# A change to a kernel

A Trainium2 kernel in Tile for eight cores. Each change is traced through the code before it is run; then its result is given, and at the end why.

## The inputs

From the reference program:

~~~python
D_MODEL = 2048
BATCH = 1
SEQ = 256
DEPTH = 2
RET_HEADS = 4
RET_HEAD_DIM = D_MODEL // 8
RET_V_DIM = D_MODEL // 8
RET_W = RET_HEADS * RET_HEAD_DIM
RET_VW = RET_HEADS * RET_V_DIM
RET_CHUNK = 128
ROPE_BASE = 10000.0
LRU_W = D_MODEL // 2
LRU_BLOCKS = 8
LRU_BW = LRU_W // LRU_BLOCKS
LRU_CONV = 4
LRU_C = 8.0
MOBA_HEADS = 16
MOBA_HEAD_DIM = D_MODEL // MOBA_HEADS
MOBA_W = MOBA_HEADS * MOBA_HEAD_DIM
MOBA_BLOCK = 256
MOBA_TOPK = 3
MOBA_QCHUNK = 32
REL_BUCKETS = 32
REL_MAX_DIST = 128
D_FF = 11 * D_MODEL // 4
FFN_CONV = 3
EPS = 1e-6
EV_IN = 3 * RET_W + RET_VW + 2 * LRU_W
EV_CAT = RET_VW + LRU_W
OD_IN = 3 * MOBA_W
kernel_name = "hybrid_retention_rglru_moba_convffn"
_drawn_inputs = setup_float32
def setup_float32(seed: int = 0) -> dict:
    key = jax.random.key(0)
    ks = jax.random.split(key, 24)
    ne = (DEPTH + 1) // 2
    no = DEPTH // 2
    f32 = jnp.float32
    def nrm(k, shape, fan):
        return jax.random.normal(k, shape, f32) * (fan ** -0.5)
    def gain(k, shape):
        return 1.0 + 0.02 * jax.random.normal(k, shape, f32)
    def small(k, shape):
        return 0.01 * jax.random.normal(k, shape, f32)
    u = jax.random.uniform(ks[11], (ne, LRU_W), f32, minval=0.9, maxval=0.999)
    p = u ** (1.0 / LRU_C)
    lam = jnp.log(p) - jnp.log1p(-p)
    return {
        "x": jax.random.normal(ks[0], (BATCH, SEQ, D_MODEL), f32),
        "norm_mix": gain(ks[1], (DEPTH, D_MODEL)),
        "norm_ffn": gain(ks[2], (DEPTH, D_MODEL)),
        "ev_w_in": nrm(ks[3], (ne, D_MODEL, EV_IN), D_MODEL),
        "ret_norm": gain(ks[4], (ne, RET_VW)),
        "lru_conv_w": nrm(ks[5], (ne, LRU_CONV, LRU_W), LRU_CONV),
        "lru_conv_b": small(ks[6], (ne, LRU_W)),
        "lru_w_a": nrm(ks[7], (ne, LRU_BLOCKS, LRU_BW, LRU_BW), LRU_BW),
        "lru_b_a": small(ks[8], (ne, LRU_W)),
        "lru_w_i": nrm(ks[9], (ne, LRU_BLOCKS, LRU_BW, LRU_BW), LRU_BW),
        "lru_b_i": small(ks[10], (ne, LRU_W)),
        "lru_lambda": lam,
        "ev_w_out": nrm(ks[12], (ne, EV_CAT, D_MODEL), EV_CAT),
        "od_w_in": nrm(ks[13], (no, D_MODEL, OD_IN), D_MODEL),
        "q_norm": gain(ks[14], (no, MOBA_HEAD_DIM)),
        "k_norm": gain(ks[15], (no, MOBA_HEAD_DIM)),
        "od_w_out": nrm(ks[16], (no, MOBA_W, D_MODEL), MOBA_W),
        "rel_bias": 0.1 * jax.random.normal(ks[17], (REL_BUCKETS, MOBA_HEADS), f32),
        "ffn_w_up": nrm(ks[18], (DEPTH, D_MODEL, 2 * D_FF), D_MODEL),
        "ffn_conv_w": nrm(ks[19], (DEPTH, FFN_CONV, 2 * D_FF), FFN_CONV),
        "ffn_conv_b": small(ks[20], (DEPTH, 2 * D_FF)),
        "ffn_w_down": nrm(ks[21], (DEPTH, D_FF, D_MODEL), D_FF),
    }
def setup_float32(seed=0):
    import zlib
    import numpy as np
    out = dict(_drawn_inputs(seed))
    spreads = {}
    factors = {'norm_ffn': 2.71,
     'ret_norm': 6.013,
     'lru_conv_b': 2.689,
     'lru_b_a': 64.0,
     'lru_b_i': 54.247,
     'q_norm': 8.0,
     'k_norm': 8.0,
     'rel_bias': 26.333,
     'ffn_conv_b': 5.542}
    for name, (base, spread) in spreads.items():
        noise = np.random.default_rng([zlib.crc32(name.encode()), seed]).standard_normal(out[name].shape)
        drawn = base * np.exp(spread * noise) if base else spread * noise
        out[name] = __import__('jax').numpy.asarray(drawn.astype(out[name].dtype))
    for name, factor in factors.items():
        out[name] = (out[name] * factor).astype(out[name].dtype)
    return out
def setup_inputs():
    return {k: jnp.asarray(v).astype(jnp.bfloat16) for k, v in setup_float32(0).items()}
~~~

## The kernel

This version passes the check below. Parts that the changes do not touch are left out, as marked.

~~~python
import math
import numpy as np
import ml_dtypes
import concourse.bass as bass
from concourse import mybir
BF = mybir.dt.bfloat16
F16 = mybir.dt.float16
F32 = mybir.dt.float32
ALU = mybir.AluOpType
ACT = mybir.ActivationFunctionType
AX = mybir.AxisListType
EPS = 1e-6
# ... lines 13 to 23 left out
def _constants():
# ... lines 25 to 29 left out
    trig = np.ascontiguousarray(np.stack([cos, sin], 1)).astype(np.float16)
# ... lines 31 to 48 left out
def kernel(tc, ins, outs):
# ... lines 50 to 59 left out
    rr_d = nc.dram_tensor("rr_scratch", [2, 384], BF)
    pid = nc.partition_id()
    V, S, P, T, SP = nc.vector, nc.scalar, nc.gpsimd, nc.tensor, nc.sync
    import contextlib
    es = contextlib.ExitStack()
    with es:
        cp = es.enter_context(tc.sbuf_pool(name="const", bufs=1))
        wp = es.enter_context(tc.sbuf_pool(name="wts", bufs=1))
        bp = es.enter_context(tc.sbuf_pool(name="bufs", bufs=1))
        sp = es.enter_context(tc.sbuf_pool(name="work", bufs=2))
        pm = es.enter_context(tc.psum_pool(name="pm", bufs=5))
        pa = es.enter_context(tc.psum_pool(name="pa", bufs=3))
        def ct(shape, dt, name):
            return cp.tile(shape, dt, name=name, tag=name)
        def bt(shape, dt, tag):
            return bp.tile(shape, dt, name=tag, tag=tag)
        groups_ = {}
        for g_, names in {
            "s05": "cv0 cv1 cv2 cv3 gel vtail xch ta tb th gls gx vt sq2",
            "h05": "sqx qn dg2 fo",
            "h25": "sT",
            "b1k": "aa tz t1 uu x2 sq4 pr pT kk qx vz rr2 qg",
            "b2k": "qs lg rn tr rq",
            "rcx": "ssq0 s8 mx sm",
        }.items():
            for nm in names.split():
                groups_[nm] = g_
        nbufs = {"s05": 8, "h05": 4, "h25": 2, "b1k": 6, "b2k": 3, "rcx": 6}
        def wk(shape, dt, tag):
            g_ = groups_.get(tag, tag)
            return sp.tile(shape, dt, name=tag, tag=g_, bufs=nbufs.get(g_, 2))
        def mm_ps(shape, dt=F32):
            return pm.tile(shape, dt, name="mm", tag="mm")
        def ax_ps(shape, dt=F32):
            return pa.tile(shape, dt, name="ax", tag="ax")
        bulk = []
        def bulk_dma(depth=3, **kw):
            ins_ = SP.dma_start(**kw)
            if len(bulk) >= depth:
                tc.add_manual_dep(ins_.ins, bulk[-depth].ins.name,
                                  mybir.DependencyInfo(mybir.DependencyClass.Sync, mybir.DependencyReason.DATA),
                                  reason="pace bulk loads")
            bulk.append(ins_)
            return ins_
        rows = ct([128, 128], BF, "rows")
        V.memset(rows[:], 0.0)
        S.dma_start(out=rows[0:16, :], in_=ins["norm_mix"][0, :].rearrange("(a b) -> a b", b=128))
        xtok = []
        idb = ct([128, 256], BF, "idb")
        S.dma_start(out=idb[:], in_=idb_d[:, :])
# ... lines 110 to 115 left out
        S.dma_start(out=idf[:], in_=idf_d[:, :])
# ... lines 117 to 120 left out
        role, hh = pid % 2, pid // 2
        col0 = [hh * 256 + 1024 * g_ + role * dr for g_, dr in enumerate((4096, 4096, 1024))]
        trig = bt([128, 2, 256], F16, "tabs")
        pcc = ct([128, 257], F32, "pcc")
        lwai = ct([128, 2, 2, 128], BF, "lwai")
        idh = ct([128, 128], F16, "idh")
        xsl = bt([128, 2, 256], BF, "xsl")
        for g_ in range(3):
# ... lines 129 to 160 left out
        for gv in range(2):
# ... lines 162 to 173 left out
        P.dma_start(out=rel[0:32, :], in_=ins["rel_bias"][:, :])
        oneh = wk([33, 384], BF, "pr")
        P.dma_start(out=oneh[:], in_=oneh_d[:, :])
        oneb = ct([128, 385], BF, "oneb")
        V.memset(oneb[:, 0:128], 1.0 / 128)
        V.memset(oneb[:, 128:129], 1.0 / 2048)
        V.memset(oneb[:, 129:257], 1.0 / 256)
        V.memset(oneb[:, 257:385], 1.0)
        epsc = ct([128, 1], F32, "epsc")
        V.memset(epsc[:], EPS)
        cols = ct([128, 128], F32, "cols")
        tp = ax_ps([128, 128], BF)
        T.transpose(tp[:, 0:16], rows[0:16, :], idb[0:16, 0:16])
        V.tensor_copy(cols[:, 0:16], tp[:, 0:16])
        mhalf = ct([128, 4], F32, "mhalf")
        V.memset(mhalf[:], -0.5)
        def rsq(dst, src, w):
# ... lines 191 to 204 stand in the diff
            for hb in range(2):
                ps = mm_ps([128, 8, 128], BF)
                for j in range(8):
                    k = 8 * hb + j
                    T.transpose(ps[:, j, :], xtok[n][:, 128 * k:128 * k + 128], idb[:, 0:128])
                V.tensor_tensor(out=xg[:, 8 * hb:8 * hb + 8, :], in0=ps[:],
                                in1=cols[:, 8 * hb:8 * hb + 8].unsqueeze(2).to_broadcast([128, 8, 128]), op=ALU.mult)
            xg0.append(xg)
            junk = bt([128, 2048], BF, "hr11")
            ssq = wk([128, 1], F32, "ssq0")
            S.activation(out=junk[:], in_=xtok[n][:], func=ACT.Square, scale=1.0 / math.sqrt(2048.0), accum_out=ssq[:])
            S.activation(out=ssq[:], in_=ssq[:], func=ACT.Ln, bias=epsc[:])
            S.activation(out=ssq[:], in_=ssq[:], func=ACT.Exp, scale=-0.5)
            ps = ax_ps([128, 128])
            T.matmul(ps[:], lhsT=ssq[:].to_broadcast([128, 128]), rhs=idf[:], start=True, stop=True)
            rb = wk([128, 128], F32, f"rb{n}")
            S.copy(rb[:], ps[:])
            st0.append(rb)
        def C(j):
            return cols[:, j:j + 1]
        def load_out(src, tag):
            t = wp.tile([128, 16, 256], BF, name=tag, tag="wout")
# ... lines 227 to 244 stand in the diff
            for q in range(4):
                t = wp.tile([128, 2, 6, 256], BF, name=f"wdn{q}", tag=f"wdn{q}")
                for R in range(2):
                    bulk_dma(out=t[:, R, 0:5, :], in_=src[2 * q + R, 0:640, :].rearrange("(j p) c -> p j c", p=128))
                    P.memset(t[64:128, R, 5, :], 0.0)
                    bulk_dma(out=t[0:64, R, 5, :], in_=src[2 * q + R, 640:704, :])
                ts.append(t)
            return ts
        def load_in1():
            src = ins["od_w_in"][0].rearrange("(k p) (g c) -> p k g c", p=128, c=2048)
            ts = []
            for q in range(4):
                t = wp.tile([128, 4, 3, 256], BF, name=f"win1{q}", tag=f"win{q}")
                for g in range(3):
                    bulk_dma(out=t[:, :, g, :], in_=src[:, 4 * q:4 * q + 4, g, bass.ds(pid * 256, 256)])
# ... lines 260 to 266 stand in the diff
            S.activation(out=sq[:], in_=xres[:, n], func=ACT.Square)
            V.tensor_tensor(out=pay[:, 0:256].rearrange("p (a t) -> p a t", a=2), in0=xres[:, n],
                            in1=cols2[:, gcol:gcol + 2].unsqueeze(2).to_broadcast([128, 2, 128]), op=ALU.mult)
            return pay, sq
        def x_send(cc, sem, pre, every):
            pay, sq = pre
            ps = ax_ps([128, 1])
            for j in range(2):
                T.matmul(ps[:], lhsT=sq[:, j, :], rhs=oneb[:, 128:129], start=(j == 0), stop=(j == 1))
            S.copy(pay[:, 256:258].bitcast(F32), ps[:])
            inc = cc.remote_dma_broadcast_einops(every[:].bitcast(F32), pay[:].bitcast(F32), remote_sem=sem, repeat="R p f -> S p R f")
            cc.wait_inc(sem, inc, acquire=[every[:]])
        def adv(g, n=None):
            while n is None or n > 0:
                if next(g, None) is None:
                    return
                n = None if n is None else n - 1
# ... lines 284 to 290 stand in the diff
        hidA = [bt([128, 3, 128], BF, f"hida{n}") for n in range(2)]
        hidB = [bt([128, 3, 128], BF, f"hidb{n}") for n in range(2)]
        for n in range(2):
            V.memset(hidB[n][64:128, 2, :], 0.0)
        usb, last_gelu = [], []
        def ffn_up(l, n, gi, every, st, cc, sems, recv):
            wup = wup_l[l]
            groups = [[0, 5, 1, 6], [2, 7, 3, 8], [4, 9, 10]]
            hs = [hidA[n], hidB[n]]
            grp = groups[gi]
            ps = mm_ps([128, 4, 128])
            for s, ft in enumerate(grp):
                for k in range(16):
# ... lines 304 to 310 stand in the diff
                    V.tensor_tensor(out=usn(n, grp[s:s + w_]), in0=ps[:, s:s + w_, :],
                                    in1=rb[:].unsqueeze(1).to_broadcast([128, w_, 128]), op=ALU.mult)
            cvs = {}
            for s, ft in enumerate(grp):
                c = wk([128, 128], F32, f"cv{s}")
                if ft < 5:
                    wc = [5 * (3 * l + k) + ft for k in range(3)]
                    bc = 66 + 5 * l + ft
                elif ft < 10:
# ... lines 320 to 326 left out
                S.activation(out=c[:], in_=usb[0][:, sl, o + 2:o + 130], func=ACT.Identity,
                             scale=cols2[:, wc[2]:wc[2] + 1], bias=cols2[:, bc:bc + 1])
# ... lines 329 to 343 left out
            if gi == 1 or gi == 2:
                i = gi - 1
                inc = cc.remote_dma_broadcast_einops(recv[i][:], hs[i][:].rearrange("p a t -> p (a t)"), remote_sem=sems[i], repeat="R p f -> S p R f")
                cc.wait_inc(sems[i], inc, acquire=[recv[i][:]])
        slot = {ft: i for i, ft in enumerate([0, 5, 1, 6, 2, 7, 3, 8, 4, 9, 10])}
# ... lines 349 to 351 left out
        def ffn_down(l, recv, ps):
            wdn = wdn_l[l]
            first = True
            for i in range(2):
                for R in range(8):
                    for j in range(3):
                        jj = 3 * i + j
                        last = i == 1 and R == 7 and j == 2
                        for f in range(2):
                            bank_mm(ps[:, f, :], wdn[R // 2][:, R % 2, jj, 128 * f:128 * f + 128],
                                    recv[i][:, R, 128 * j:128 * j + 128], first, last)
                            first = False
# ... lines 364 to 370 stand in the diff
        h_r = [[bt([128, 8, 384], BF, f"hr{n}{i}") for i in range(2)] for n in range(2)]
        es.enter_context(tc.manual_schedule(engines={mybir.EngineType.PE}))
        with tc.collective(replica_groups=GROUPS, sems=12,
                           shared_outs=[t[:] for t in (*cat_r, *lru_r, *x_r, *x2_r, *h_r[0], *h_r[1])]) as cc:
# ... lines 375 to 382 stand in the diff
            state = bt([128, 2, 256], F16, "state")
            lrp = bt([128, 2, 2, 128], F16, "sgp")
            V.memset(lrp[:], 0.0)
# ... lines 386 to 394 stand in the diff
            rbs = [st0[n][:].unsqueeze(1).to_broadcast([128, 2, 128]) for n in range(2)]
            qk = [wk([128, 2, 2, 128], F16, "qk") for n in range(2)]
            xcl, gls, tri = (xg0[i // 2][:, 16 + 4 * (i % 2):20 + 4 * (i % 2), :].rearrange("p (b h) t -> p b (h t)", b=2) for i in range(3))
            project(0, 0)
            cols2 = ct([128, 128], F32, "cols2")
            tp = ax_ps([128, 128], BF)
            T.transpose(tp[:, 0:34], rows[0:34, :], idb[0:34, 0:34])
            V.tensor_copy(cols[:, 16:34], tp[:, 16:34])
            dv = ct([128, 12], F32, "dv")
            V.tensor_scalar(out=dv[:, 0:2], in0=cols[:, 16:18], scalar1=0.5, scalar2=None, op0=ALU.mult)
            lt = ct([128, 8], F32, "lt")
            lam = cols[:, 32:34]
            V.scalar_tensor_tensor(out=lt[:, 0:2], in0=lam, scalar=-1.0, in1=lam, op0=ALU.mult, op1=ALU.max)
            S.activation(out=lt[:, 2:4], in_=lt[:, 0:2], func=ACT.Exp, scale=-1.0)
            S.activation(out=lt[:, 4:6], in_=lt[:, 2:4], func=ACT.Ln, bias=1.0)
            V.tensor_scalar(out=lt[:, 6:8], in0=lam, scalar1=-1.0, scalar2=0.0, op0=ALU.mult, op1=ALU.max)
            V.tensor_tensor(out=lt[:, 4:6], in0=lt[:, 4:6], in1=lt[:, 6:8], op=ALU.add)
            V.tensor_scalar(out=dv[:, 2:4], in0=lt[:, 4:6], scalar1=-4.0, scalar2=None, op0=ALU.mult)
            V.tensor_scalar(out=dv[:, 4:6], in0=lt[:, 4:6], scalar1=4.0, scalar2=None, op0=ALU.mult)
            dgs = bt([128, 14, 128], F16, "bias")
            V.tensor_tensor(out=dgs[:], in0=idf[:].unsqueeze(1).to_broadcast([128, 14, 128]),
# ... lines 416 to 424 stand in the diff
                    o = 128 * n
                    V.tensor_tensor(out=xl[:, :, 3 + o:131 + o], in0=psA[n][:, 0:2, :], in1=rbs[n], op=ALU.mult)
                for n in range(2):
                    o = 128 * n
                    xcp = ax_ps([128, 2, 128])
                    for b in range(2):
                        T.matmul(xcp[:, b, :], lhsT=dgs[:, 8 + b, :], rhs=oneb[:, 257:385], start=True, stop=False)
                        for k in range(4):
                            T.matmul(xcp[:, b, :], lhsT=dgs[:, 2 * k + b, :], rhs=xl[:, b, o + k:o + k + 128], start=False, stop=(k == 3))
# ... lines 434 to 443 left out
                for b in range(2):
                    S.activation(out=aa[:, b, :], in_=trr[:, b, :], func=ACT.Exp, scale=dv[:, 2 + b:3 + b], bias=dv[:, 2 + b:3 + b])
                V.tensor_tensor(out=t1, in0=aa, in1=aa, op=ALU.mult)
                for b in range(2):
                    S.activation(out=tz[:, b, :], in_=trr[:, b, :], func=ACT.Tanh, scale=dv[:, 4 + b:5 + b], bias=dv[:, 4 + b:5 + b])
                V.scalar_tensor_tensor(out=uu, in0=tri, scalar=1.0, in1=xcl, op0=ALU.add, op1=ALU.mult)
                V.scalar_tensor_tensor(out=t1, in0=t1, scalar=1.0, in1=tz, op0=ALU.add, op1=ALU.mult)
                S.activation(out=t1, in_=t1, func=ACT.Sqrt, scale=0.25)
                V.tensor_tensor(out=uu, in0=uu, in1=t1, op=ALU.mult)
                for b in range(2):
                    V.tensor_tensor_scan(out=hst[:, b, :], data0=aa[:, b, :], data1=uu[:, b, :], initial=0.0, op0=ALU.mult, op1=ALU.add)
            for g_ in (1, 2):
                for n in range(2):
# ... lines 457 to 479 stand in the diff
                    V.scalar_tensor_tensor(out=lrp[:, n], in0=hst[:, :, o:o + 128], scalar=0.5, in1=gls[:, :, o:o + 128], op0=ALU.mult, op1=ALU.mult)
            for n in range(2):
                inc = cc.remote_dma_broadcast_einops(lru_r[n][:].bitcast(F32), lrp[:, n].rearrange("p a t -> p (a t)").bitcast(F32),
# ... lines 483 to 550 stand in the diff
            for n in range(2):
                for j in range(2):
                    T.transpose(tp[:, 2 * n + j, :], xsl[:, n, 128 * j:128 * j + 128], idb[:, 0:128])
            V.tensor_copy(xres[:].rearrange("p a b t -> p (a b) t"), tp[:])
            wdn_l[0] = load_down(0)
            win1 = load_in1()
            pso = [mm_ps([128, 2, 128]) for n in range(2)]
            for n in range(2):
                for r in range(4):
                    for b in range(2):
                        for f in range(2):
                            bank_mm(pso[n][:, f, :], wout0[:, 8 + 2 * r + b, 128 * f:128 * f + 128], lru_r[n][:, 2 * r + 1, 128 * b:128 * b + 128],
                                    r == 0 and b == 0 and f == 0, False)
            pre = []
            for n in range(2):
                cr = cat_r[n]
                rn = wk([128, 4, 256], F16, "rn")
                V.tensor_tensor(out=rn[:], in0=cr[:, 0::2, :], in1=cr[:, 1::2, :], op=ALU.mult)
                for k in range(8):
                    for f in range(2):
                        bank_mm(pso[n][:, f, :], wout0[:, k, 128 * f:128 * f + 128], rn[:, k // 2, 128 * (k % 2):128 * (k % 2) + 128], False, k == 7)
                add_res(n, pso[n])
                pre.append(x_pre(n, 90))
            for n in range(2):
                x_send(cc, sem[2 + n], pre[n], x_r[n])
            rps = ax_ps([2, 384])
# ... lines 577 to 586 stand in the diff
            st = [[], []]
            def up(l, n, gi):
                return ffn_up(l, n, gi, x_r[n], st[n], cc, sem[4 + 2 * n:6 + 2 * n], h_r[n])
# ... lines 590 to 606 stand in the diff
            g = ffn_down(0, h_r[1], psd)
            adv(g, 24)
            x_send(cc, sem[8], pre[0], x2_r[0])
            adv(g)
            wdn_l[1] = load_down(1)
            add_res(1, psd)
            pre.append(x_pre(1, 88))
            kT = bt([128, 2, 256], F16, "xl")
            vtok = bt([128, 2, 256], F16, "state")
            att = [{}, {}]
            def in_proj(n):
                ev, a = x2_r[n], att[n]
                a["ps"] = mm_ps([128, 4, 128])
# ... lines 620 to 634 left out
                V.tensor_tensor(out=qs[:], in0=a["ps"][:], in1=a["rb"][:].unsqueeze(1).to_broadcast([128, 4, 128]), op=ALU.mult)
# ... lines 636 to 638 left out
            def qk_norm(n):
                a, o = att[n], 128 * n
                sps = ax_ps([128, 4, 128])
                T.matmul(sps[:].rearrange("p h t -> p (h t)"), lhsT=oneb[:, 0:128], rhs=a["sq"][:].rearrange("p h t -> p (h t)"), start=True, stop=True)
                rq = wk([128, 4, 128], F32, "rq")
                S.activation(out=rq[:], in_=sps[:], func=ACT.Ln, bias=epsc[:])
                S.activation(out=rq[:], in_=rq[:], func=ACT.Exp, scale=-0.5)
                qn = wk([128, 2, 128], F16, "qn")
                qs = a["qs"]
                V.scalar_tensor_tensor(out=qn[:], in0=qs[:, 0:2, :], scalar=dv[:, 6:7], in1=rq[:, 0:2, :], op0=ALU.mult, op1=ALU.mult)
                V.scalar_tensor_tensor(out=kT[:, :, o:o + 128], in0=qs[:, 2:4, :], scalar=cols2[:, 95:96], in1=rq[:, 2:4, :], op0=ALU.mult, op1=ALU.mult)
                a["qn"] = qn
            def scores(n):
# ... lines 652 to 665 left out
                dg2 = wk([128, 2, 128], F16, "dg2")
# ... lines 667 to 669 left out
            def probs(n):
                a = att[n]
                tps2 = ax_ps([128, 2, n + 1, 128])
                for h in range(2):
                    for b in range(n + 1):
                        T.matmul(tps2[:, h, b, :], lhsT=a["pr"][:, h, 128 * b:128 * b + 128], rhs=a["dg2"][:, h, :], start=True, stop=True)
                pT = wk([128, 2, 2, 128], F16, "pT")
                S.copy(pT[:, :, 0:n + 1, :], tps2[:])
                a["pT"] = pT
            def weigh(n):
                a = att[n]
                ops = ax_ps([128, 2, 128])
                for h in range(2):
                    for b in range(n + 1):
                        T.matmul(ops[:, h, :], lhsT=vtok[:, b, 128 * h:128 * h + 128], rhs=a["pT"][:, h, b, :], start=(b == 0), stop=(b == n))
                pay = wk([128, 2, 128], F16, "payc")
                V.tensor_copy(pay[:], ops[:])
                return pay
            def send_att(cc, sem, n, pay):
                inc = cc.remote_dma_broadcast_einops(cat_r[n][:].bitcast(F32), pay[:].rearrange("p h t -> p (h t)").bitcast(F32),
# ... lines 690 to 727 stand in the diff
                cr = cat_r[n]
                for k in range(16):
                    for f in range(2):
                        bank_mm(ps[:, f, :], wout1[:, k, 128 * f:128 * f + 128], cr[:, k // 2, 128 * (k % 2):128 * (k % 2) + 128], k == 0 and f == 0, k == 15)
                        yield 1
            def to_token(n):
                xp = ax_ps([128, 2, 128])
                for j in range(2):
                    T.transpose(xp[:, j, :], xres[:, n, j, :], idf[:])
                S.copy(xtk[:, n].rearrange("p (a f) -> p a f", a=2), xp[:])
            pso = mm_ps([128, 2, 128])
# ... lines 739 to 743 left out
            pre = [x_pre(0, 92)]
            send_att(cc, sem, 1, weigh(1))
            x_send(cc, sem[2], pre[0], x_r[0])
            to_token(0)
            pso = mm_ps([128, 2, 128])
            adv(out_proj(1, pso))
            add_res(1, pso)
            pre.append(x_pre(1, 92))
            st = [[], []]
            def up(l, n, gi):
                return ffn_up(l, n, gi, x_r[n], st[n], cc, sem[4 + 2 * n:6 + 2 * n], h_r[n])
            g = up(1, 0, 0)
            adv(g, 18)
# ... lines 757 to 770 stand in the diff
                wdn = wdn_l[1]
                ps = mm_ps([128, 256])
                first = True
                for i in range(2):
                    for R in range(8):
                        for j in range(3):
                            T.matmul(ps[:], lhsT=h_r[n][i][:, R, 128 * j:128 * j + 128], rhs=wdn[R // 2][:, R % 2, 3 * i + j, :],
                                     start=first, stop=(i == 1 and R == 7 and j == 2))
                            first = False
                fo = wk([128, 256], BF, "fo")
                V.tensor_tensor(out=fo[:], in0=ps[:], in1=xtk[:, n], op=ALU.add)
                inc = cc.remote_dma_broadcast_einops(fin[n][:], fo[:], remote_sem=sem[8 + n], repeat="R p f -> S p R f")
                cc.wait_inc(sem[8 + n], inc, acquire=[fin[n][:]])
                SP.dma_start(out=out[0, 128 * n:128 * n + 128, :], in_=fin[n][:].rearrange("p r f -> p (r f)"))
~~~

## The check

Each version is built for the chip and then run in the instruction-level simulator with its race detector on. The run must end, and the outputs must be finite and agree with the reference within bounds. A version can fail by a data race, a semaphore race, a deadlock, NaN or inf, wrong values, a read of memory that it has not written, or a refusal by the build. The simulator fills memory that was never written with NaN and refuses most reads of bytes that still belong to an earlier tile. Tile gives a tile its slot at its first write; tiles of one tag take their slots in the order in which the code first writes them, while other ready work may be reordered; a deadlock over slots is found when the kernel is built.

## Change 1, to the kernel above

~~~diff
--- before.py
+++ after.py
@@ -191,14 +191,12 @@
             tmp = wk([128, w], F32, "mx")
             V.tensor_scalar(out=tmp[:], in0=src, scalar1=EPS, scalar2=None, op0=ALU.add)
             P.tensor_tensor(out=dst, in0=tmp[:], in1=mhalf[:, 0:w], op=ALU.pow)
-        def rstd_bc(ssq_col, tag):
-            rc = wk([128, 1], F32, "rc" + tag[-1])
-            rsq(rc[:], ssq_col, 1)
+        def rstd_bc(rc, tag):
             ps = ax_ps([128, 128])
             T.matmul(ps[:], lhsT=rc[:].to_broadcast([128, 128]), rhs=idf[:], start=True, stop=True)
             rb = wk([128, 128], F32, "rb" + tag[-1])
             S.copy(rb[:], ps[:])
-            return rc, rb
+            return rb
         xg0, st0 = [], []
         for n in range(2):
             xg = wp.tile([128, 24, 128], F16, name=f"xg{n}", tag=f"wdn{2 + n}")
@@ -227,18 +225,22 @@
             for q in range(4):
                 bulk_dma(out=t[:, 4 * q:4 * q + 4, :], in_=src[512 * q:512 * q + 512, :].rearrange("(k p) c -> p k c", p=128))
             return t
-        def load_up(l):
+        def load_up(l, parts=(0, 1, 2), after=None, depth=3):
             src = ins["ffn_w_up"][l]
-            ts = [wp.tile([128, 4, 1408], BF, name=f"wup{q}", tag=f"wup{q}") for q in range(4)]
+            if 0 in parts:
+                wup_l[l] = [wp.tile([128, 4, 1408], BF, name=f"wup{q}", tag=f"wup{q}") for q in range(4)]
+            ts = wup_l[l]
             vs = [src[512 * q:512 * q + 512, :].rearrange("(k p) c -> p k c", p=128) for q in range(4)]
-            for c0, cn in ((0, 256), (256, 384)):
+            for part in parts:
+                c0, cn, step, base_ = ((0, 256, 640, 0), (256, 384, 640, 256), (640, 64, 64, 1280))[part]
                 for q in range(4):
                     for gv in range(2):
-                        bulk_dma(out=ts[q][:, :, 640 * gv + c0:640 * gv + c0 + cn], in_=vs[q][:, :, bass.ds(pid * 704 + 5632 * gv + c0, cn)])
-            for q in range(4):
-                for gv in range(2):
-                    bulk_dma(out=ts[q][:, :, 1280 + 64 * gv:1344 + 64 * gv], in_=vs[q][:, :, bass.ds(pid * 704 + 5632 * gv + 640, 64)])
-            return ts
+                        i_ = bulk_dma(depth, out=ts[q][:, :, base_ + step * gv:base_ + step * gv + cn],
+                                      in_=vs[q][:, :, bass.ds(pid * 704 + 5632 * gv + c0, cn)])
+                        if after is not None:
+                            tc.add_manual_dep(i_.ins, after.ins.name, mybir.DependencyInfo(mybir.DependencyClass.Sync, mybir.DependencyReason.DATA),
+                                              reason="exchanges first")
+                            after = None
         def load_down(l):
             src = ins["ffn_w_down"][l].rearrange("(R q) c -> R q c", q=704)
             ts = []
@@ -260,7 +262,8 @@
                 ts.append(t)
             return ts
         wout0 = load_out(ins["ev_w_out"][0], "wout0")
-        wup_0 = load_up(0)
+        wup_l, wdn_l = {}, {}
+        load_up(0, (0,))
         def x_pre(n, gcol):
             pay = wk([128, 258], F16, "payx")
             sq = wk([128, 2, 128], BF, "sqx")
@@ -284,7 +287,9 @@
         def x_stats(every, tag):
             s8 = wk([128, 1], F32, "s8")
             V.tensor_reduce(out=s8[:], in_=every[:, :, 256:258].bitcast(F32).rearrange("p r o -> p (r o)"), op=ALU.add, axis=AX.X)
-            return rstd_bc(s8[:], tag)
+            rc = wk([128, 1], F32, "rc" + tag[-1])
+            rsq(rc[:], s8[:], 1)
+            return rc
         def bank_mm(ps, lhsT, rhs, first, last):
             T.matmul(ps, lhsT=lhsT, rhs=rhs, start=first, stop=last, skip_group_check=True)
         lru_r = [bt([128, 8, 256], F16, t) for t in ("us", "sgr1")]
@@ -304,7 +309,7 @@
                     bank_mm(ps[:, s, :], wup[k // 4][:, k % 4, 128 * ft:128 * ft + 128],
                             every[:, k // 2, 128 * (k % 2):128 * (k % 2) + 128], k == 0, k == 15)
                     yield 1
-            rb = st[1]
+            rb = st[0]
             for s, ft in enumerate(grp):
                 if s % 2 == 0:
                     w_ = min(2, len(grp) - s)
@@ -364,7 +369,6 @@
                             yield 1
         def add_res(n, ps):
             V.tensor_tensor(out=xres[:, n], in0=ps[:], in1=xres[:, n], op=ALU.add)
-        wup_l, wdn_l = {0: wup_0}, {}
         cat_r = [bt([128, 8, 256], F16, f"catr{n}") for n in range(2)]
         x_r = [bt([128, 8, 258], F16, f"xr{n}") for n in range(2)]
         x2_r = [bt([128, 8, 258], F16, f"x2r{n}") for n in range(2)]
@@ -375,8 +379,9 @@
             sem = cc.sems
             psA, psB = [], []
             for n in range(2):
-                psA.append(mm_ps([128, 4, 128]))
+                psA.append(mm_ps([128, 2, 128]))
                 psB.append(mm_ps([128, 2, 128]))
+            psC = mm_ps([128, 4, 128])
             xl = bt([128, 2, 3 + 256], F16, "xl")
             V.memset(xl[:, :, 0:3], 0.0)
             hst = bt([128, 2, 256], F32, "hst")
@@ -386,9 +391,9 @@
             def project(n, g_):
                 for k in range(16):
                     for s in range(2):
-                        dst = psB[n][:, s, :] if g_ == 2 else psA[n][:, 2 * g_ + s, :]
+                        dst = (psA[n][:, s, :], psB[n][:, s, :], psC[:, 2 * n + s, :])[g_]
                         bank_mm(dst, w0[k][:, 256 * g_ + 128 * s:256 * g_ + 128 * s + 128], xg0[n][:, k, :],
-                                k == 0 and s == 0 and g_ != 1, k == 15)
+                                k == 0 and s == 0 and not (g_ == 2 and n == 1), k == 15)
             big = [wp.tile([128, 6, 256], F32, name=f"mix{q}", tag=f"wdn{q}") for q in range(2)]
             aa, tz, t1 = (big[0][:, 2 * i:2 * i + 2, :] for i in range(3))
             uu, trr, x2 = (big[1][:, 2 * i:2 * i + 2, :] for i in range(3))
@@ -416,9 +421,20 @@
                             in1=cols[:, 18:32].unsqueeze(2).to_broadcast([128, 14, 128]), op=ALU.mult)
             project(1, 0)
             qg = [wk([128, 2, 2, 128], F16, "qg") for n in range(2)]
+            ta = [wk([128, 2, 128], F16, "ta") for n in range(2)]
+            tb = [wk([128, 2, 128], F16, "tb") for n in range(2)]
+            def evac_rotate(n, i, ps):
+                o = 128 * n
+                V.tensor_tensor(out=qg[n][:, i], in0=ps, in1=rbs[n], op=ALU.mult)
+                cb2 = trig[:, 0, o:o + 128].unsqueeze(1).to_broadcast([128, 2, 128])
+                sb2 = trig[:, 1, o:o + 128].unsqueeze(1).to_broadcast([128, 2, 128])
+                V.tensor_tensor(out=ta[n][:], in0=qg[n][:, i], in1=cb2, op=ALU.mult)
+                V.tensor_tensor(out=tb[n][:], in0=qg[n][:, i], in1=sb2, op=ALU.mult)
+                V.tensor_tensor(out=qk[n][:, i, 0, :], in0=ta[n][:, 0], in1=tb[n][:, 1], op=ALU.subtract)
+                V.tensor_tensor(out=qk[n][:, i, 1, :], in0=ta[n][:, 1], in1=tb[n][:, 0], op=ALU.add)
             with tc.If(role == 0) as cmp:
                 for n in range(2):
-                    V.tensor_tensor(out=qg[n][:, 0], in0=psA[n][:, 0:2, :], in1=rbs[n], op=ALU.mult)
+                    evac_rotate(n, 0, psA[n][:])
             with cmp.Else():
                 S.preload_act_table_set("exp_and_others")
                 for n in range(2):
@@ -457,23 +473,18 @@
                     project(n, g_)
             with tc.If(role == 0) as cmp:
                 for n in range(2):
-                    o = 128 * n
-                    V.tensor_tensor(out=qg[n][:, 1], in0=psA[n][:, 2:4, :], in1=rbs[n], op=ALU.mult)
-                    cb2 = trig[:, 0, o:o + 128].unsqueeze(1).to_broadcast([128, 2, 128])
-                    sb2 = trig[:, 1, o:o + 128].unsqueeze(1).to_broadcast([128, 2, 128])
-                    ta, tb = wk([128, 2, 128], F16, "ta"), wk([128, 2, 128], F16, "tb")
-                    for d in range(2):
-                        V.tensor_tensor(out=ta[:], in0=qg[n][:, :, d, :], in1=cb2, op=ALU.mult)
-                        V.tensor_tensor(out=tb[:], in0=qg[n][:, :, 1 - d, :], in1=sb2, op=ALU.mult)
-                        V.tensor_tensor(out=qk[n][:, :, d, :], in0=ta[:], in1=tb[:], op=(ALU.add if d else ALU.subtract))
+                    evac_rotate(n, 1, psB[n][:])
             with cmp.Else():
                 S.preload_act_table_set("exp_and_others")
                 for n in range(2):
                     o = 128 * n
-                    V.tensor_tensor(out=gls[:, :, o:o + 128], in0=psA[n][:, 2:4, :], in1=rbs[n], op=ALU.mult)
+                    V.tensor_tensor(out=gls[:, :, o:o + 128], in0=psB[n][:], in1=rbs[n], op=ALU.mult)
                 S.activation(out=x2, in_=gls, func=ACT.Square, scale=math.sqrt(0.044715))
                 V.scalar_tensor_tensor(out=x2, in0=x2, scalar=1.0, in1=gls, op0=ALU.add, op1=ALU.mult)
                 S.activation(out=x2, in_=x2, func=ACT.Tanh, scale=math.sqrt(2.0 / math.pi))
+                for n in range(2):
+                    V.tensor_tensor(out=ta[n][:], in0=psC[:, 2 * n:2 * n + 2, :], in1=rbs[n], op=ALU.mult)
+                    S.activation(out=tb[n][:], in_=ta[n][:], func=ACT.Tanh, scale=0.5)
                 V.scalar_tensor_tensor(out=gls, in0=x2, scalar=1.0, in1=gls, op0=ALU.add, op1=ALU.mult)
                 for n in range(2):
                     o = 128 * n
@@ -483,68 +494,95 @@
                                                      remote_sem=sem[10 + n], repeat="R p f -> S p R f")
                 cc.wait_inc(sem[10 + n], inc, acquire=[lru_r[n][:]])
             pays = [wk([128, 2, 128], F16, "payc") for n in range(2)]
-            for n in range(2):
-                with tc.If(role == 0) as cmp:
-                    S.preload_act_table_set("natural_log_exp_and_others")
-                    vf = wk([128, 2, 128], F16, "gx")
-                    V.tensor_tensor(out=vf[:], in0=psB[n][:], in1=rbs[n], op=ALU.mult)
+            def send_cat(n):
+                inc = cc.remote_dma_broadcast_einops(cat_r[n][:].bitcast(F32), pays[n][:].rearrange("p a t -> p (a t)").bitcast(F32),
+                                                     remote_sem=sem[n], repeat="R p f -> S p R f")
+                cc.wait_inc(sem[n], inc, acquire=[cat_r[n][:]])
+            def silu_out(n):
+                V.scalar_tensor_tensor(out=pays[n][:], in0=tb[n][:], scalar=1.0, in1=ta[n][:], op0=ALU.add, op1=ALU.mult)
+            def mean_sq(sqr):
+                msb = ax_ps([128, 128])
+                for j in range(2):
+                    T.matmul(msb[:], lhsT=oneb[:, 129:257], rhs=sqr[:, j, :], start=(j == 0), stop=(j == 1))
+                return msb
+            def ret_out(n, ret, rr2):
+                for e in range(2):
+                    V.scalar_tensor_tensor(out=pays[n][:, e, :], in0=ret[:, e, :], scalar=dv[:, e:e + 1], in1=rr2[:], op0=ALU.mult, op1=ALU.mult)
+            ret1 = mm_ps([128, 2, 128])
+            qx = wk([128, 2, 128], F16, "qx")
+            with tc.If(role == 0) as cmp:
+                S.preload_act_table_set("natural_log_exp_and_others")
+                vf = [wk([128, 2, 128], F16, "gx") for n in range(2)]
+                vt = [wk([128, 2, 128], F16, "vt") for n in range(2)]
+                sT = [wk([128, 128], F16, "sT") for n in range(2)]
+                def values(n):
+                    V.tensor_tensor(out=vf[n][:], in0=psC[:, 2 * n:2 * n + 2, :], in1=rbs[n], op=ALU.mult)
+                def value_rows(n):
+                    vp = ax_ps([128, 2, 128], F16)
+                    for j in range(2):
+                        T.transpose(vp[:, j, :], vf[n][:, j, :], idh[:])
+                    return vp
+                def chunk_scores(n):
                     sc = ax_ps([128, 128])
                     for j in range(2):
                         T.matmul(sc[:], lhsT=qk[n][:, 1, j, :], rhs=qk[n][:, 0, j, :], start=(j == 0), stop=(j == 1))
-                    sT = wk([128, 128], F16, "sT")
-                    V.tensor_tensor(out=sT[:], in0=sc[:], in1=pcc[:, 0:128], op=ALU.mult)
-                    if n == 0:
-                        kt = ax_ps([128, 2, 128], F16)
-                        for j in range(2):
-                            T.transpose(kt[:, j, :], qk[0][:, 1, j, :], idh[:])
-                        kk = wk([128, 2, 128], F16, "kk")
-                        S.copy(kk[:], kt[:])
-                    else:
-                        qx = wk([128, 2, 128], F16, "qx")
-                        V.tensor_tensor(out=qx[:], in0=qk[1][:, 0], in1=pcc[:, 128:256].unsqueeze(1).to_broadcast([128, 2, 128]), op=ALU.mult)
-                    vp = ax_ps([128, 2, 128], F16)
+                    return sc
+                values(0)
+                vp = value_rows(0)
+                V.tensor_copy(vt[0][:], vp[:])
+                values(1)
+                kt = ax_ps([128, 2, 128], F16)
+                for j in range(2):
+                    T.transpose(kt[:, j, :], qk[0][:, 1, j, :], idh[:])
+                kk = wk([128, 2, 128], F16, "kk")
+                S.copy(kk[:], kt[:])
+                sc = chunk_scores(0)
+                V.tensor_tensor(out=sT[0][:], in0=sc[:], in1=pcc[:, 0:128], op=ALU.mult)
+                vz = wk([128, 256], F16, "vz")
+                V.tensor_scalar(out=vz[:], in0=vt[0][:].rearrange("p a t -> p (a t)"), scalar1=pcc[:, 256:257], scalar2=None, op0=ALU.mult)
+                vp = value_rows(1)
+                V.tensor_copy(vt[1][:], vp[:])
+                ret = ax_ps([128, 2, 128])
+                for e in range(2):
+                    bank_mm(ret[:, e, :], vt[0][:, e, :], sT[0][:], e == 0, True)
+                sqr = wk([128, 2, 128], BF, "sq2")
+                S.activation(out=sqr[:], in_=ret[:], func=ACT.Square)
+                sc = chunk_scores(1)
+                V.tensor_tensor(out=sT[1][:], in0=sc[:], in1=pcc[:, 0:128], op=ALU.mult)
+                sps2 = ax_ps([128, 2, 256])
+                for j in range(2):
+                    T.matmul(sps2[:, j, :], lhsT=kk[:, j, :], rhs=vz[:], start=True, stop=True)
+                S.copy(state[:], sps2[:])
+                V.tensor_tensor(out=qx[:], in0=qk[1][:, 0], in1=pcc[:, 128:256].unsqueeze(1).to_broadcast([128, 2, 128]), op=ALU.mult)
+                msb = mean_sq(sqr)
+                rr2 = wk([128, 128], F32, "rr2")
+                S.activation(out=rr2[:], in_=msb[:], func=ACT.Ln, bias=epsc[:])
+                S.activation(out=rr2[:], in_=rr2[:], func=ACT.Exp, scale=-0.5)
+                for e in range(2):
+                    bank_mm(ret1[:, e, :], vt[1][:, e, :], sT[1][:], e == 0, False)
+                ret_out(0, ret, rr2)
+            with cmp.Else():
+                silu_out(0)
+            send_cat(0)
+            with tc.If(role == 0) as cmp:
+                for e in range(2):
                     for j in range(2):
-                        T.transpose(vp[:, j, :], vf[:, j, :], idh[:])
-                    vt = wk([128, 2, 128], F16, "vt")
-                    V.tensor_copy(vt[:], vp[:])
-                    ret = ax_ps([128, 2, 128])
-                    for e in range(2):
-                        bank_mm(ret[:, e, :], vt[:, e, :], sT[:], e == 0, n == 0)
-                    if n == 1:
-                        for e in range(2):
-                            for j in range(2):
-                                bank_mm(ret[:, e, :], state[:, j, 128 * e:128 * e + 128], qx[:, j, :], False, j == 1)
-                    sqr = wk([128, 2, 128], BF, "sq2")
-                    S.activation(out=sqr[:], in_=ret[:], func=ACT.Square)
-                    if n == 0:
-                        vz = wk([128, 256], F16, "vz")
-                        V.tensor_scalar(out=vz[:], in0=vt[:].rearrange("p a t -> p (a t)"), scalar1=pcc[:, 256:257], scalar2=None, op0=ALU.mult)
-                        sps2 = ax_ps([128, 2, 256])
-                        for j in range(2):
-                            T.matmul(sps2[:, j, :], lhsT=kk[:, j, :], rhs=vz[:], start=True, stop=True)
-                    msb = ax_ps([128, 128])
-                    for j in range(2):
-                        T.matmul(msb[:], lhsT=oneb[:, 129:257], rhs=sqr[:, j, :], start=(j == 0), stop=(j == 1))
-                    rr2 = wk([128, 128], F32, "rr2")
-                    S.activation(out=rr2[:], in_=msb[:], func=ACT.Ln, bias=epsc[:])
-                    S.activation(out=rr2[:], in_=rr2[:], func=ACT.Exp, scale=-0.5)
-                    if n == 0:
-                        S.copy(state[:], sps2[:])
-                    for e in range(2):
-                        V.scalar_tensor_tensor(out=pays[n][:, e, :], in0=ret[:, e, :], scalar=dv[:, e:e + 1], in1=rr2[:], op0=ALU.mult, op1=ALU.mult)
-                with cmp.Else():
-                    S.preload_act_table_set("exp_and_others")
-                    gg = wk([128, 2, 128], F16, "ta")
-                    V.tensor_tensor(out=gg[:], in0=psB[n][:], in1=rbs[n], op=ALU.mult)
-                    th = wk([128, 2, 128], F16, "tb")
-                    S.activation(out=th[:], in_=gg[:], func=ACT.Tanh, scale=0.5)
-                    V.scalar_tensor_tensor(out=pays[n][:], in0=th[:], scalar=1.0, in1=gg[:], op0=ALU.add, op1=ALU.mult)
-                inc = cc.remote_dma_broadcast_einops(cat_r[n][:].bitcast(F32), pays[n][:].rearrange("p a t -> p (a t)").bitcast(F32),
-                                                     remote_sem=sem[n], repeat="R p f -> S p R f")
-                cc.wait_inc(sem[n], inc, acquire=[cat_r[n][:]])
+                        bank_mm(ret1[:, e, :], state[:, j, 128 * e:128 * e + 128], qx[:, j, :], False, j == 1)
+                sqr = wk([128, 2, 128], BF, "sq2")
+                S.activation(out=sqr[:], in_=ret1[:], func=ACT.Square)
+                msb = mean_sq(sqr)
+                me = wk([128, 128], F32, "rr2")
+                V.tensor_scalar(out=me[:], in0=msb[:], scalar1=EPS, scalar2=None, op0=ALU.add)
+                rr2 = wk([128, 128], F32, "rr2")
+                P.tensor_tensor(out=rr2[:], in0=me[:], in1=mhalf[:, 0:1].to_broadcast([128, 128]), op=ALU.pow)
+                ret_out(1, ret1, rr2)
+            with cmp.Else():
+                silu_out(1)
+            send_cat(1)
             tp = ax_ps([128, 128], BF)
             T.transpose(tp[:, 0:96], rows2[0:96, :], idb[0:96, 0:96])
-            V.tensor_copy(cols2[:, 0:96], tp[:, 0:96])
+            gate = V.tensor_copy(cols2[:, 0:96], tp[:, 0:96])
+            load_up(0, (1, 2), gate, 2)
             V.tensor_scalar(out=dv[:, 6:7], in0=cols2[:, 94:95], scalar1=128.0 ** -0.5, scalar2=None, op0=ALU.mult)
             xres = bt([128, 2, 2, 128], F32, "xres")
             tp = ax_ps([128, 4, 128], BF)
@@ -577,10 +615,8 @@
             T.matmul(rps[:], lhsT=rel[:], rhs=oneh[:], start=True, stop=True)
             rrs = wk([2, 384], BF, "pr")
             V.tensor_copy(rrs[:], rps[:])
-            SP.dma_start(out=rr_d[:, :], in_=rrs[:])
+            S.dma_start(out=rr_d[:, :], in_=rrs[:])
             U = bt([128, 2, 256], BF, "xsl")
-            base = rr_d[:, :]
-            SP.dma_start(out=U[:], in_=bass.AP(base.tensor, 0, [[1, 128], [384, 2], [1, 256]]))
             wout1 = load_out(ins["od_w_out"][0], "wout1")
             usb.append(bt([128, 11, 258], F16, "us"))
             V.memset(usb[0][:, :, 0:2], 0.0)
@@ -590,17 +626,24 @@
             for n in range(2):
                 g = up(0, n, 0)
                 adv(g, 24)
-                st[n].extend(x_stats(x_r[n], f"f{n}"))
+                st[n].append(rstd_bc(x_stats(x_r[n], f"f{n}"), f"f{n}"))
                 adv(g)
             for n in range(2):
                 for gi in (1, 2):
                     adv(up(0, n, gi))
-            wup_l[1] = load_up(1)
+                if n == 0:
+                    base = rr_d[:, :]
+                    S.dma_start(out=U[:], in_=bass.AP(base.tensor, 0, [[1, 128], [384, 2], [1, 256]]))
+            load_up(1)
             pre = []
             psd = mm_ps([128, 2, 128])
             adv(ffn_down(0, h_r[0], psd))
             add_res(0, psd)
             pre.append(x_pre(0, 88))
+            tps = ax_ps([128, 2, 256])
+            T.matmul(tps[:].rearrange("p h j -> p (h j)"), lhsT=idb[:, 128:256], rhs=U[:].rearrange("p h j -> p (h j)"), start=True, stop=True)
+            bias = bt([128, 2, 256], F32, "bias")
+            V.tensor_copy(bias[:], tps[:])
             with tc.issue_after(last_gelu[0].ins):
                 S.preload_act_table_set("natural_log_exp_and_others")
             psd = mm_ps([128, 2, 128])
@@ -690,38 +733,33 @@
                                                      remote_sem=sem[n], repeat="R p f -> S p R f")
                 cc.wait_inc(sem[n], inc, acquire=[cat_r[n][:]])
             g = in_proj(0)
+            adv(g, 12)
+            x_send(cc, sem[9], pre[1], x2_r[1])
             adv(g, 24)
-            x_send(cc, sem[9], pre[1], x2_r[1])
-            adv(g, 16)
-            att[0]["rc"], att[0]["rb"] = x_stats(x2_r[0], "m0")
-            adv(g, 24)
+            att[0]["rc"] = x_stats(x2_r[0], "m0")
+            att[0]["rb"] = rstd_bc(att[0]["rc"], "m0")
+            adv(g, 28)
             qk_scale(0)
             adv(g, 24)
             qk_norm(0)
+            att[1]["rc"] = x_stats(x2_r[1], "m1")
             adv(g)
             g = in_proj(1)
-            adv(g, 26)
-            tps = ax_ps([128, 2, 256])
-            T.matmul(tps[:].rearrange("p h j -> p (h j)"), lhsT=idb[:, 128:256], rhs=U[:].rearrange("p h j -> p (h j)"), start=True, stop=True)
-            bias = bt([128, 2, 256], F32, "bias")
-            V.tensor_copy(bias[:], tps[:])
-            adv(g, 4)
+            adv(g, 24)
+            att[1]["rb"] = rstd_bc(att[1]["rc"], "m1")
+            adv(g, 8)
             scores(0)
-            adv(g, 10)
-            att[1]["rc"], att[1]["rb"] = x_stats(x2_r[1], "m1")
-            adv(g, 24)
+            adv(g, 32)
             qk_scale(1)
-            adv(g, 6)
-            probs(0)
+            adv(g, 12)
         fin = [bt([128, 8, 256], BF, t) for t in ("sgr1", "fin1")]
         with tc.collective(replica_groups=GROUPS, sems=10,
                            shared_outs=[t[:] for t in (*cat_r, *x_r, *h_r[0], *h_r[1], *fin)]) as cc:
             sem = cc.sems
-            adv(g, 8)
+            probs(0)
+            adv(g)
+            qk_norm(1)
             send_att(cc, sem, 0, weigh(0))
-            adv(g, 10)
-            qk_norm(1)
-            adv(g)
             scores(1)
             xtk = bt([128, 2, 256], F32, "hst")
             def out_proj(n, ps):
@@ -757,14 +795,17 @@
             x_send(cc, sem[3], pre[1], x_r[1])
             to_token(1)
             adv(g, 6)
-            st[0].extend(x_stats(x_r[0], "f0"))
+            st[0].append(rstd_bc(x_stats(x_r[0], "f0"), "f0"))
             adv(g)
             for gi in (1, 2):
-                adv(up(1, 0, gi))
-            g = up(1, 1, 0)
-            adv(g, 24)
-            st[1].extend(x_stats(x_r[1], "f1"))
-            adv(g)
+                if gi == 2:
+                    rc1 = x_stats(x_r[1], "f1")
+                g = up(1, 0, gi)
+                adv(g, 24)
+                if gi == 2:
+                    st[1].append(rstd_bc(rc1, "f1"))
+                adv(g)
+            adv(up(1, 1, 0))
             for gi in (1, 2):
                 adv(up(1, 1, gi))
             for n in range(2):
~~~

### Trace

1. Hunks in order.
 - `rstd_bc` takes an `rc` tile and returns only `rb`; ax pool, tags `rb0/rb1`.
 - `load_up` gains `parts`, `after`, `depth`; tags `wup0..3`, SP DMAs, manual dependencies.
 - `wup_l, wdn_l` are created earlier; only part 0 loads at first.
 - `x_stats` makes `rc0/rc1` itself; `ffn_up` reads `st[0]`.
 - `psA`, `psB` are 2x128 each; new `psC` is 4x128; `project` changes destinations and start flags.
 - `evac_rotate`, and `ta`, `tb` pairs taken from group `s05`.
 - Retention is split into two If blocks with `ret1` (mm), `qx`, `vf`, `vt`, `sT`; semaphores 0 and 1 through `send_cat`.
 - The `rr_d` DMAs move from SP to ACT; the `U` load is later, the `bias` matmul earlier.
 - Attention order and the `adv` counts change; the layer 1 FFN statistics move.

2. Weight columns. The tuples are (c0, cn, step, base). Part 0 gives columns 0:256 and 640:896. Part 1, `(256, 384, 640, 256)`, gives 256:640 and 896:1280. Part 2, `(640, 64, 64, 1280)`, gives 1280:1344 and 1344:1408. Together they cover 1408 columns, with source offsets `pid * 704 + 5632 * gv + c0` as in the old code. `wup_l[0]` is set when `0 in parts` and reused for parts 1 and 2. `load_up(1)` uses all parts. Group 0, `[0, 5, 1, 6]`, needs columns 0:256 and 640:896, which is part 0. Names and bytes agree.

3. Can `gate` close a cycle with SP? The first part-1 DMA waits for the copy into `cols2`, which needs a PE transpose traced after `send_cat(1)`. The work before it needs `w0`, `rows2` and `trig`, all loaded earlier in the code. Later SP loads (`load_down(0)`, `load_in1`) wait for releases of `xg0`, `big` and `w0`, whose readers also precede the gate. The old first use of `wup` is after `x_send`. No printed edge runs from a later SP load back to the gate.

4. `project`. Trip g_=0, n=0, k=0: s=0 starts on `psA[0]`, s=1 has start False. The Trainium skill's PSUM page says that a `first_mm` matmul clears the bits of the whole bank over the quadrants written, and that a later flagless matmul overwrites where the bit is clear. So s=1 overwrites, and k=1..15 add. For g_=2, n=0 starts `psC` once; n=1 has `not (g_ == 2 and n == 1)` False, so its columns 256:512 have clear bits and overwrite at k=0. The loop `for g_ in (1, 2): for n` runs n=0 first. `psC` is 4*128*4 = 2048 bytes, one bank. `psB` has its own start for each n. The values are right.

5. mm slots. Five tiles: psA0, psA1, psB0, psB1, psC, with `bufs=5`. The sixth, `ret1`, is first written in the third If. psA0's last reader is in the first If/Else, so a slot is free. `pso` takes two slots of psA1 and psB0/psB1, all evacuated by then. pm 5 plus pa 3 makes 8 banks. No cycle.

6. ax slots inside the first retention If, PE in code order. vp0 takes slot 1, kt slot 2, sc0 slot 3. vp1 takes slot 1 after the `vt[0]` copy, ret slot 2 after the `kk` copy, sc1 slot 3 after `sT[0]`. sps2 takes slot 1 after `vt[1]`, msb slot 3 after `sT[1]`. ret stays until `ret_out(0, ...)`, and no later allocation in the block needs its slot. `sT[1]` needs only `qk`; `vt[1]` needs `vf[1]`. Each wait points backward.

7. Group `s05`, 8 slots. ta0, tb0, ta1, tb1 live to `silu_out(1)`; gx0, gx1, vt0, vt1 fill the rest. Is the ninth, `sqr`, stuck? Its producer follows `ret`, and `vf[0]`'s last readers are the transposes of `value_rows(0)`, earlier on PE. So its slot is free. The second `sqr` finds gx1 or vt0 free.

8. Group `b1k`, 6 slots. `oneh` holds one until the `rps` matmul. Then come qg0, qg1, kk, vz, qx: six. rr2 takes a `qg` slot, since those tiles end in the second If; `me` takes the other, and the last rr2 that of kk or vz, read by the `sps2` matmul. The old code also passed six allocations with `oneh` held, so slots come from a free list, not a strict rotation. `sT` has two slots for two tiles.

9. Rotation values. Old d=0 was x0*cos - x1*sin; new is `ta[n][:, 0] - tb[n][:, 1]`. Old d=1 was x1*cos + x0*sin; new is `ta[n][:, 1] + tb[n][:, 0]`. The i=1 call overwrites `ta` after the i=0 reads, an ordinary WAR that Tile tracks.

10. `ret1` across two Ifs. First block: e=0 starts, e=1 overwrites cleared columns, stop False. Second block: start False, bits set, so `state` times `qx` adds. `mean_sq` and the transposes use other banks. Role 1 never touches `ret1`. `qx` and `state` are written in the first block and read in the second on the same role. On role 1, `silu_out` reads ta and tb written in the second Else for both n. Every read has a writer on its own path.

11. New pow: `P.tensor_tensor(out=rr2[:], in0=me[:], in1=mhalf[:, 0:1].to_broadcast(...), op=ALU.pow)`. All operands are in SBUF; `me` is copied out of PSUM by VectorE, so the skill's rule that GpSimd cannot touch PSUM holds. The same op stands in `rsq`. (msb+EPS)^-0.5 equals the Ln/Exp form. `mhalf` is filled in full.

12. Activation tables. The second Else preloads `exp_and_others`, the set that serves its Tanh. Third block then-side: natural-log set, for Ln, Exp, Square, copy. Fourth block: only Square follows, already used after such a join in `x_pre`. No wrong table is visible.

13. `rr_d`. Write and read are both ACT DMAs now. Does the move drop an order? The skill's DMA page says that one queue does not order two DMAs; the order must come from a completion wait. The same tensor dependency serves as when both were on SP, and the two calls stand in the same order. `U` reuses `xsl` after its transposes. `bias` reuses the tag of `dgs`, whose readers are in the first If's Else. `bias` is copied before `scores(0)`. It closes.

14. Statistics. `st[n]` holds one `rb`, appended after 24 yields of at least 48, before `rb = st[0]` runs. For layer 1, n=1: `rc1` and the append occur in gi=2 of n=0, before `up(1, 1, 0)`. `x_r[1]` was sent earlier on every core, so the wait cannot circle between cores. `rc` stays a tile, as users of `att[n]["rc"]` expect.

15. Attention counts. in_proj(0): 12+24+28 = 64, then `qk_scale(0)`; the old was 24+16+24 = 64. in_proj(1): 24+8+32 = 64; the old was 26+4+10+24 = 64. `adv(g)` completes `vtok` before `qk_norm(1)`, `weigh(0)` and `scores(1)`. `probs(0)` now lies inside the second collective but only touches local tiles. Semaphores 8 and 9 still get one send each.

16. Left-out lines (434 to 443, 620 to 638) may take other slots; nothing printed shows a conflict. No certain fault was found. The riskiest new access is the `ret1` accumulation across two Ifs, closed by `bank_mm(ret1..., e == 0, False)` followed by the start-False matmuls on the same role. The residual risk is slot pressure in `s05` and `b1k`. The forecast is a pass.

Verdict before the run: it passes the check (chance of passing: 77 in 100).

### Result

The version deadlocked.

~~~text
concourse.bass_interp.DeadlockException: Deadlock detected!
Tile us_918 (needed by I-919, InstMemset from kernel.py::622) is waiting for a slot of tag 'us' (without tag= or offset=, a tile's tag is its name) of pool 'bufs' (bufs=1); all of that tag's slots are held by us_274.
Tile gx_661 (needed by I-649, BassTileConditionalBlock from kernel.py::513) is waiting for a slot of tag 's05' of pool 'work' (bufs=8); only 4 of that tag's slots are held (by ta_394, ta_395, tb_396, tb_397), but this control-flow block can't start until as many are free as its body uses.
If the tiles on a line above must be live at the same time, raise bufs= for their tag or give some of them another tag.
Core 0, ins I-713, InstRemoteDMABroadcastHostgenTriggerAnt from kernel.py::498 deadlocked waiting for instruction I-711, InstTensorScalarPtr from kernel.py::510 to complete in instruction I-713
Core 0, ins I-713, InstRemoteDMABroadcastHostgenTriggerAnt from kernel.py::498 deadlocked waiting for instruction I-710, InstTensorScalarPtr from kernel.py::510 to complete in instruction I-713
Core 0, ins I-713, InstRemoteDMABroadcastHostgenTriggerAnt from kernel.py::498 deadlocked waiting for instruction I-712, InstTensorScalarPtr from kernel.py::502 to complete in instruction I-713
Core 0, ins I-714, InstRemoteWaitInc from kernel.py::500 deadlocked waiting for instruction I-713, InstRemoteDMABroadcastHostgenTriggerAnt from kernel.py::498 to complete in instruction I-714
Core 0, ins I-721, InstRegisterAlu from kernel.py::567 deadlocked waiting for instruction I-649, BassTileConditionalBlock from kernel.py::513 to start in instruction I-721
Core 0, ins I-715, BassTileConditionalBlock from kernel.py::567 deadlocked waiting for instruction I-700, InstTensorCopy from kernel.py::555 to complete in instruction I-715
Core 0, ins I-715, BassTileConditionalBlock from kernel.py::567 deadlocked waiting for instruction I-701, InstTensorTensor from kernel.py::556 to complete in instruction I-715
[cut]
~~~

## Trying a fix

The message names the block at line 513: its `gx_661` wants tag `s05` (bufs=8), only 4 slots are held, by `ta_394`, `ta_395`, `tb_396`, `tb_397`, and the block needs its body's slots free before it starts. Its then-arm takes two `gx`, two `vt` and one `sq2`: five, against 8 - 4 = 4. The change set this off by making `ta` and `tb` live pairs until `silu_out(1)`, which follows this block, and by putting both chunks' `vf` and `vt` in one body. Step 7 counted on a release inside the body, which comes too late for the entry condition. The waits for `us_918` and the send at 498 follow from it. A repair must take one slot of demand away. Moving `sq2` to `h05`, whose printed tiles are also 512 bytes, adds no SBUF; a ninth `s05` slot would.

~~~diff
--- before.py
+++ after.py
@@ -76,6 +76,6 @@
         groups_ = {}
         for g_, names in {
-            "s05": "cv0 cv1 cv2 cv3 gel vtail xch ta tb th gls gx vt sq2",
-            "h05": "sqx qn dg2 fo",
+            "s05": "cv0 cv1 cv2 cv3 gel vtail xch ta tb th gls gx vt",
+            "h05": "sqx qn dg2 fo sq2",
             "h25": "sT",
             "b1k": "aa tz t1 uu x2 sq4 pr pT kk qx vz rr2 qg",
~~~

The block then asks for four `s05` slots with four free, and for one of the four `h05` slots, whose other printed users come later. The `b1k` demand of `kk`, `vz`, `qx` and `rr2` is four beside the held `oneh`, so five of six. No pool grows. The remaining risk is a later fault hidden by this deadlock, such as PSUM slots across the blocks or the deferred loads; the slot counts there look sufficient. Chance of passing: 80 in 100.

The patched version passed the check.

The run confirms that the message's deadlock is gone and that no other fault shows in the check; the patched version was not run on a chip. The patch cures the fault for the check. It takes one `h05` slot in each retention block: the first `sq2` tile is last read by `mean_sq` in the first block, before the second is written. "A repair must take one slot of demand away" is false: `"s05": 9` would supply the slot, if SBUF has room for it; that was not run. "until `silu_out(1)`" holds for n=1 only; `ta[0]` and `tb[0]` end with `silu_out(0)`, inside the block.

## Why change 1 failed

The message states the rule that decides the case: a control-flow block "can't start until as many are free as its body uses". A slot that is held when an If block is due to start is not free for the tiles that its body first writes, even where the held tile is last read in that block. Before the change, `ta` and `tb` were made inside one arm of the second If, and `gg` and `th` inside the Else of the block that used them, so none of them spanned these blocks.

On a chip. The build stops while the instructions are being ordered, so no program exists and nothing reaches a chip.

The trace in hindsight. Step 7 went wrong. It had the right tiles and reached the ninth, then closed with "So its slot is free." That takes for granted that the body puts `sqr` in a slot of its own that it has released, and so uses only four. A body can reuse its own slots, as its eight `ax` tiles over three slots show. But an If is scheduled as one unit, and four free `s05` slots were not enough, so this body was counted at all five; with `sq2` in another group, the patched version passed. Step 7 also lets `ta0` and `tb0` live to `silu_out(1)`; they end with `silu_out(0)`, which does not help, since that lies inside the stuck block. The counts that it needed, and `"s05": 8`, were all printed.

Step 8 counts `b1k` in the same tile-by-tile way. It also miscounts the old code: two `qg`, `kk`, `qx`, `vz` and two `rr2` are seven allocations, not six. Step 16 named `s05` as residual risk but did not add 4 + 5 against 8.

To carry over. When a change makes a tile live across Tile If blocks, add, for that tile's tag, the slots held when each block starts to the tiles its body first-writes, and compare with `bufs`. Where the sum is larger, do not count on a release inside the body to make up the difference, least of all when the held tiles are last read in that block or a later one.
